# A change to a kernel

A Trainium2 kernel in raw Bass. Each change is traced through the code before it is run; then its result is given, and at the end why.

## The inputs

From the reference program:

~~~python
D_MODEL = 1024
BATCH = 1
SEQ = 512
DEPTH = 2
N_A_LAYERS = DEPTH // 2
N_B_LAYERS = DEPTH - N_A_LAYERS
CONV_WIDTH = 3
N_HEADS = 16
HEAD_DIM = D_MODEL // N_HEADS
N_KV_HEADS = 4
GQA_GROUP = N_HEADS // N_KV_HEADS
CMP_BLOCK = 32
CMP_STRIDE = 16
CMP_HIDDEN = 4 * HEAD_DIM
SEL_BLOCK = 64
SEL_TOP = 16
WINDOW = 512
Q_BLOCK = 128
N_EXPERTS = 16
N_GROUPS = 4
EXPERTS_PER_GROUP = N_EXPERTS // N_GROUPS
TOP_K = 2
D_FF_EXPERT = D_MODEL // 2
ALPHA = (2 * DEPTH) ** 0.25
BETA = (8 * DEPTH) ** -0.25
LN_EPS = 1e-5
NEG = -1e30
FORCE = 1e9
kernel_name = "hybrid_shortconv_nsa_yoco_moe"
_drawn_inputs = setup_inputs
def setup_inputs(seed: int = 0) -> dict:
    key = jax.random.key(seed)
    ks = jax.random.split(key, 24)
    f32 = jnp.float32
    D = D_MODEL
    nrm = lambda k, shape, s: jax.random.normal(k, shape, f32) * s
    gate_pattern = jnp.repeat(jnp.array([0.0, 0.0, 1.0, 0.0, 0.0, 1.0], f32), D)
    return {
        "x": nrm(ks[0], (BATCH, SEQ, D), 1.0),
        "c": nrm(ks[1], (BATCH, D), 1.0),
        "ada_w": nrm(ks[2], (DEPTH, D, 6 * D), 0.1 * D ** -0.5),
        "ada_b": gate_pattern[None, :] + nrm(ks[3], (DEPTH, 6 * D), 0.02),
        "ln_g": 1.0 + nrm(ks[4], (DEPTH, 2, D), 0.02),
        "ln_b": nrm(ks[5], (DEPTH, 2, D), 0.02),
        "conv_w_in": nrm(ks[6], (N_A_LAYERS, D, 3 * D), D ** -0.5),
        "conv_w": nrm(ks[7], (N_A_LAYERS, CONV_WIDTH, D), CONV_WIDTH ** -0.5),
        "conv_b": nrm(ks[8], (N_A_LAYERS, D), 0.02),
        "conv_w_out": nrm(ks[9], (N_A_LAYERS, D, D), BETA * D ** -0.5),
        "w_kv": nrm(ks[10], (D, 6 * N_KV_HEADS * HEAD_DIM), D ** -0.5),
        "cmp_pe": nrm(ks[11], (2, CMP_BLOCK, HEAD_DIM), 0.02),
        "cmp_w1": nrm(ks[12], (2, CMP_BLOCK * HEAD_DIM, CMP_HIDDEN), (CMP_BLOCK * HEAD_DIM) ** -0.5),
        "cmp_b1": nrm(ks[13], (2, CMP_HIDDEN), 0.02),
        "cmp_w2": nrm(ks[14], (2, CMP_HIDDEN, HEAD_DIM), CMP_HIDDEN ** -0.5),
        "cmp_b2": nrm(ks[15], (2, HEAD_DIM), 0.02),
        "w_qg": nrm(ks[16], (N_B_LAYERS, D, N_HEADS * HEAD_DIM + 3 * N_HEADS), D ** -0.5),
        "b_g": nrm(ks[17], (N_B_LAYERS, 3 * N_HEADS), 0.02),
        "w_o": nrm(ks[18], (N_B_LAYERS, N_HEADS * HEAD_DIM, D), BETA * (N_HEADS * HEAD_DIM) ** -0.5),
        "router_w": nrm(ks[19], (D, N_EXPERTS), D ** -0.5),
        "router_bias": nrm(ks[20], (N_EXPERTS,), 0.01),
        "w_gu": nrm(ks[21], (DEPTH, N_EXPERTS, D, 2 * D_FF_EXPERT), D ** -0.5),
        "w_down": nrm(ks[22], (DEPTH, N_EXPERTS, D_FF_EXPERT, D), BETA * D_FF_EXPERT ** -0.5),
    }
def setup_inputs(seed=0):
    import zlib
    import numpy as np
    out = dict(_drawn_inputs(seed))
    spreads = {}
    factors = {'cmp_pe': 13.681, 'cmp_b1': 5.288, 'cmp_b2': 4.704, 'b_g': 26.675}
    for name, (base, spread) in spreads.items():
        noise = np.random.default_rng([zlib.crc32(name.encode()), seed]).standard_normal(out[name].shape)
        drawn = base * np.exp(spread * noise) if base else spread * noise
        out[name] = __import__('jax').numpy.asarray(drawn.astype(out[name].dtype))
    for name, factor in factors.items():
        out[name] = (out[name] * factor).astype(out[name].dtype)
    return out
~~~

## The kernel

This version passes the check below. Parts that the changes do not touch are left out, as marked.

~~~python
from contextlib import ExitStack
import concourse.bass as bass
from concourse import mybir
F32 = mybir.dt.float32
F32R = mybir.dt.float32r
BF16 = mybir.dt.bfloat16
U32 = mybir.dt.uint32
ALU = mybir.AluOpType
ACT = mybir.ActivationFunctionType
AX_X = mybir.AxisListType.X
P = 128
BANK = 512
D = 1024
SEQ = 512
DEPTH = 2
KD = D // P
TT = SEQ // P
NH, HD, NKV = 16, 64, 4
GQA = NH // NKV
NCMP, CMP_STRIDE, CMP_BLOCK = 31, 16, 32
NE, NG, EPG, FF = 16, 4, 4, 512
ALPHA = (2 * DEPTH) ** 0.25
LN_EPS = 1e-5
NEG = -1e30
BLK = 2048
NRAW = 6
NSPLIT = 3
NADA = 4
CAP = 128
LIMIT = CAP
EBLK = 6
SH1, SC1, G1, SH2, SC2, G2 = range(6)
C_CW, C_CB, C_B1, C_B2, C_C, C_PE, C_PES = 0, 24, 32, 36, 37, 45, 77
def hybrid_trunk(nc, x, c, ada_w, ada_b, ln_g, ln_b, conv_w_in, conv_w, conv_b, conv_w_out,
                 w_kv, cmp_pe, cmp_w1, cmp_b1, cmp_w2, cmp_b2, w_qg, b_g, w_o,
                 router_w, router_bias, w_gu, w_down, out, scratch):
    def cols4(w, kh, c0):
        return w.rearrange("(k p) n -> p k n", p=P)[:, 4 * kh:4 * kh + 4, c0:c0 + BANK]
    conv_in = [cols4(conv_w_in[0], kh, part * D + half * BANK)
               for half in range(2) for part in (1, 2, 0) for kh in range(2)]
    conv_out = [cols4(conv_w_out[0], kh, n * BANK) for n in range(2) for kh in range(2)]
    kv = [cols4(w_kv, kh, g * BANK) for g in range(3) for kh in range(2)]
    cmp1 = [cmp_w1[i].rearrange("(k p) n -> p k n", p=P)[:, 8 * kh:8 * kh + 8, :]
            for i in range(2) for kh in range(2)]
    qw = [w_qg[0].rearrange("(k p) n -> p k n", p=P)[:, :, g * 2 * P:(g + 1) * 2 * P] for g in range(NKV)]
    ow = [cols4(w_o[0], kh, n * BANK) for n in range(2) for kh in range(2)]
    B_CONV = 0
    B_COUT = B_CONV + len(conv_in)
    B_MOE = [B_COUT + len(conv_out), 0]
    B_KV = B_MOE[0] + NE * EBLK
    B_CMP = B_KV + len(kv)
    B_Q = B_CMP + len(cmp1)
    B_O = B_Q + len(qw)
    B_MOE[1] = B_O + len(ow)
    B_END = B_MOE[1] + NE * EBLK
    def shape_block(ap, src):
        return ap.rearrange("p (k n) -> p k n", n=src.shape[2])
    with ExitStack() as ctx:
        place = [(nc.sbuf_base + 31) // 32 * 32]
        def region(nbytes):
            at = place[0]
            place[0] += (nbytes + 31) // 32 * 32
            return at
        def at(name, shape, dt, offset):
            return nc.alloc_sbuf_tensor_at(name, shape, dt, offset=offset)
        def new(name, shape, dt):
            n = 1
            for s in shape[1:]:
                n *= s
            return at(name, shape, dt, region(n * (2 if dt == BF16 else 4)))
        def sem(name):
            return ctx.enter_context(nc.semaphore(name))
        class Count:
            pool = {}
            def __init__(self, name, total=0):
                if name not in Count.pool:
                    Count.pool[name] = [sem(name), 0]
                self.sem, self.base = Count.pool[name]
                Count.pool[name][1] += total
            def at(self, value):
                return self.sem, self.base + value
        w_lo_at = place[0]
        raw = new("raw", [P, NRAW, BLK], F32)
        w_lo = at("w_lo", [P, NRAW, BLK], F32R, w_lo_at)
        w_hi_at = place[0]
        w_hi = new("w_hi", [P, NSPLIT, BLK], F32R)
        KB = 1024
        X0 = region(16416)
        U0 = region(32 * KB)
        V0 = region(32 * KB)
        S0 = region(40 * KB + 128)
        A0 = region(12 * KB)
        rows = at("rows", [P, 3, D], F32, A0)
        ident = new("ident", [P, P], F32)
        identb = new("identb", [P, P], BF16)
        ones_col = new("ones_col", [P, 1], F32)
        eps_col = new("eps_col", [P, 1], F32)
        ones_b = new("ones_b", [P, P], BF16)
        before_b = new("before_b", [P, P], BF16)
        small = new("small", [P, P], F32)
        silu_c = new("silu_c", [P, KD], F32)
        ln_stat = new("ln_stat", [P, TT, 12], F32)
        ln_mv = new("ln_mv", [P, TT, 8], F32)
        slots = new("slots", [P, P], F32)
        dec16 = new("dec16", [P, NE], F32)
        dec4 = new("dec4", [P, NG], F32)
        base_e = new("base_e", [P, NE], F32)
        tokc = new("tokc", [P, TT, 2], BF16)
        mod_cols = new("mod_cols", [P, 6, KD], F32)
        acol = new("acol", [P, KD], F32)
        bcol = new("bcol", [P, KD], F32)
        rbias = new("rbias", [P, NE], F32)
        xt = at("xt", [P, TT, D], F32, X0)
        z = at("z", [P, 4, SEQ + 2], F32, X0)
        ct = at("ct", [P, 4, SEQ], F32, X0 + 4 * (SEQ + 2) * 4)
        u_hi = at("u_hi", [P, KD, SEQ], F32R, U0)
        u_lo = at("u_lo", [P, KD, SEQ], F32R, U0 + 16 * KB)
        u_t = at("u_t", [P, KD, SEQ], F32, U0 + 16 * KB)
        v_hi = at("v_hi", [P, KD, SEQ], F32R, V0)
        v_lo = at("v_lo", [P, KD, SEQ], F32R, V0 + 16 * KB)
        ada = at("ada", [P, NADA, D], F32, S0)
        acc = at("acc", [P, 2, D], F32, S0 + 16 * KB)
        bias0 = at("bias0", [P, D], F32, S0 + 24 * KB)
        modrow = at("modrow", [P, D], F32, S0 + 28 * KB)
        ada2 = at("ada2", [P, NADA, D], F32, w_lo_at)
        acc2 = at("acc2", [P, 4, D], F32, X0)
        us = at("us", [P, 2, D], F32, S0 + 32 * KB)
        arow = at("arow", [P, D], F32, S0)
        brow = at("brow", [P, D], F32, S0 + 4 * KB)
        mod_r = at("mod_r", [6 * KD, P], F32, S0 + 21 * KB)
        ytmp = at("ytmp", [P, 2, BANK], F32, S0 + 17 * KB)
        small_rows = at("small_rows", [P, P], F32, U0)
        bank = [ctx.enter_context(nc.psum_tensor(f"bank{i}", [P, BANK], F32)) for i in range(8)]
        raw_in = [sem(f"raw_in{i}") for i in range(NRAW)]
        hi_done, lo_done, blk_used = sem("hi_done"), sem("lo_done"), sem("blk_used")
        x_in = sem("x_in")
        small_clear, small_in, small_t, small_ready = (sem("small_clear"), sem("small_in"),
                                                       sem("small_t"), sem("small_ready"))
        silu_ready = sem("silu_ready")
        const_step, const_v = sem("const_step"), sem("const_v")
        row_in = [sem(f"row_in{i}") for i in range(3)]
        row_used = [sem(f"row_used{i}") for i in range(3)]
        conv_mm = sem("conv_mm")
        dve_step = sem("dve_step")
        x_back = sem("x_back")
        stored = sem("stored")
        x_full = sem("x_full")
        row_plan = []
        for l in range(DEPTH):
            row_plan += [("mod", l, SC1), ("mod", l, SH1), ("mod", l, SC2), ("g", l, 0), ("b", l, 0), ("mod", l, G1),
                         ("mod", l, G2), ("g", l, 1), ("b", l, 1)]
        ROW_SLOT = {("mod", SC1): 1, ("mod", SH1): 2, ("mod", SC2): 0, ("g", 0): 1, ("b", 0): 2, ("mod", G1): 0,
                    ("mod", G2): 0, ("g", 1): 1, ("b", 1): 2}
        mod_order = [(l, v) for l in range(DEPTH) for v in (SC1, SH1, G1, SC2, SH2, G2)]
        R = {k: i for i, k in enumerate(row_plan)}
        def row_slot(key):
            return ROW_SLOT[key[0], key[2]]
        def row_count(key):
            return sum(row_slot(k) == row_slot(key) for k in row_plan[:R[key]])
        def row(key):
            return rows[:, row_slot(key), :]
        def wait_row(eng, key):
            eng.wait_ge(row_in[row_slot(key)], 16 * (row_count(key) + 1))
        def row_free(eng, *keys):
            for key in keys:
                eng.sem_inc(row_used[row_slot(key)], 1)
        def load_block(sp, b, src):
            if b >= NRAW:
                sp.wait_ge(blk_used, b - NRAW + 1)
            sp.dma_start(shape_block(raw[:, b % NRAW, :], src), src).then_inc(raw_in[b % NRAW], 16)
        def split_hi(act, b):
            act.wait_ge(raw_in[b % NRAW], 16 * (b // NRAW + 1))
            if b >= NSPLIT:
                act.wait_ge(blk_used, b - NSPLIT + 1)
            nc.scalar.activation(w_hi[:, b % NSPLIT, :], raw[:, b % NRAW, :], ACT.Copy).then_inc(hi_done, 1)
        def split_lo(dve, b):
            dve.wait_ge(hi_done, b + 1)
            s = b % NRAW
            nc.vector.tensor_tensor(w_lo[:, s, :], raw[:, s, :], w_hi[:, b % NSPLIT, :].bitcast(F32),
                                    ALU.subtract).then_inc(lo_done, 1)
        def mm3(o, lh, ll, rh, rl, start, stop):
            nc.tensor.matmul(o, lh, rl, start=start, stop=False)
            nc.tensor.matmul(o, ll, rh, start=False, stop=False)
            return nc.tensor.matmul(o, lh, rh, start=False, stop=stop)
        def link(eng, count, step, ins):
            ins.then_inc(step, 1)
            count[0] += 1
            eng.wait_ge(step, count[0])
        dve_n = [0]
        def small_loads(eng):
            eng.wait_ge(small_clear, 1)
            half_swap = cmp_pe.rearrange("i (a h) d -> (i a) h d", h=2)
            for dst, src in (
                    (small_rows[C_CW:C_CW + 24, :], conv_w[0].rearrange("w (k p) -> (w k) p", p=P)),
                    (small_rows[C_CB:C_CB + 8, :], conv_b[0].rearrange("(k p) -> k p", p=P)),
                    (small_rows[C_B1:C_B1 + 4, :], cmp_b1.rearrange("i (h p) -> (i h) p", p=P)),
                    (small_rows[C_B2:C_B2 + 1, 0:HD], cmp_b2[0:1, :]),
                    (small_rows[C_C:C_C + KD, :], c[0].rearrange("(k p) -> k p", p=P)),
                    (small_rows[C_PE:C_PE + 32, :], cmp_pe.rearrange("i (a h) d -> (i a) (h d)", h=2)),
                    (small_rows[C_PES:C_PES + 32, 0:HD], half_swap[:, 1, :]),
                    (small_rows[C_PES:C_PES + 32, HD:P], half_swap[:, 0, :])):
                eng.dma_start(dst, src).then_inc(small_in, 16)
        N_SMALL = 8
        def constants(pool):
            nc.gpsimd.memset(ident[:], 0.0).then_inc(const_step, 1)
            nc.gpsimd.memset(ones_b[:], 1.0).then_inc(const_step, 1)
            pool.wait_ge(const_step, 2)
            nc.gpsimd.affine_select(out=ident[:], in_=ident[:], compare_op=ALU.not_equal, fill=1.0, base=0,
                                    pattern=[[-1, P]], channel_multiplier=1).then_inc(const_step, 1)
            nc.gpsimd.affine_select(out=before_b[:], in_=ones_b[:], compare_op=ALU.is_gt, fill=0.0, base=0,
                                    pattern=[[1, P]], channel_multiplier=-1).then_inc(const_step, 1)
            pool.wait_ge(const_step, 4)
            nc.gpsimd.tensor_copy(identb[:], ident[:]).then_inc(const_step, 1)
            def it(dst, pattern, base, mult):
                return nc.gpsimd.iota(dst, pattern=pattern, base=base, channel_multiplier=mult,
                                      allow_small_or_imprecise_dtypes=True)
            it(slots[:], [[1, P]], 0, 0)
            it(dec16[:], [[-1, NE]], NE, 0)
            it(dec4[:], [[-1, NG]], NG, 0)
            it(base_e[:], [[CAP, NE]], 0, 0)
            it(tokc[:, :, 0:1], [[0, TT], [0, 1]], 0, 1)
            it(tokc[:, :, 1:2], [[P, TT], [0, 1]], 0, 0).then_inc(const_step, 1)
        N_CONST = 6
# ... lines 224 to 251 left out
        def mod_store(pool, s, j):
            pool.wait_ge(*s.row_made.at(2 * (j - s.j0 + 1)))
            row_ap = s.row[0:1, (j - s.j0) % s.n_acc, :] if s.bias is None else s.row[0:1, :]
            pool.dma_start(scratch["mods"][j:j + 1, :], row_ap).then_inc(s.stored.sem, 16)
        def mod_stored(pool, j):
            s = ada_a if j < ada_a.j1 else ada_b2
            pool.wait_ge(*s.stored.at(16 * (j - s.j0 + 1 if j < ada_a.j1 else 4)))
# ... lines 259 to 269 left out
        def ada_clear(dve, s, n):
            if n >= s.n_acc:
                dve.wait_ge(*s.stored.at(16 * (n - s.n_acc + 1)))
            nc.vector.memset(s.accs[:, n % s.n_acc, :], 0.0).then_inc(s.cleared.sem, 1)
# ... lines 274 to 308 left out
            def __init__(self, ready=None, banks=(4, 5, 6, 7), split=True):
                self.banks = banks
                self.ready = ready or Count("turn_ready", TT)
                self.turned = Count("turn_turned", 2 * TT)
                self.hi, self.lo = Count("turn_hi", 2 * TT), Count("turn_lo", 2 * TT * split)
# ... lines 314 to 323 left out
        def turn_act(act, s, dst_hi, i):
            for h in range(2):
                n = 2 * i + h
                act.wait_ge(*s.turned.at(n + 1))
                nc.scalar.activation(dst_hi[:, 4 * h:4 * h + 4, i * P:(i + 1) * P],
                                     bank[s.banks[n % 4]][:].rearrange("p (k t) -> p k t", k=4),
                                     ACT.Copy).then_inc(s.hi.sem, 1)
# ... lines 331 to 363 left out
        def turn_dve_cols(dve, s, i):
            t = slice(i * P, (i + 1) * P)
            for h in range(2):
                part = (slice(None), slice(4 * h, 4 * h + 4), t)
                dve.wait_ge(*s.hi.at(2 * i + h + 1))
                nc.vector.tensor_tensor(u_lo[part], u_t[part], u_hi[part].bitcast(F32), ALU.subtract).then_inc(s.lo.sem, 1)
        def turn_dve(dve, s, dst_hi, dst_lo, i):
            for h in range(2):
                n = 2 * i + h
                dve.wait_ge(*s.hi.at(n + 1))
                part = (slice(None), slice(4 * h, 4 * h + 4), slice(i * P, (i + 1) * P))
                nc.vector.tensor_tensor(dst_lo[part], bank[s.banks[n % 4]][:].rearrange("p (k t) -> p k t", k=4),
                                        dst_hi[part].bitcast(F32), ALU.subtract).then_inc(s.lo.sem, 1)
# ... lines 377 to 391 left out
            def __init__(self, l, w):
                self.l, self.w, self.gate = l, w, ("mod", l, (G1, G2)[w])
                (self.stat, self.root, self.coef, self.norm, self.gain, self.done) = (
                    Count("ln_" + n, TT) for n in ("stat", "root", "coef", "norm", "gain", "done"))
        def norm_stats(dve, s, i):
            for h in range(2):
                b = nc.vector.bn_stats(ln_stat[:, i, 6 * h:6 * h + 6], xt[:, i, h * BANK:(h + 1) * BANK])
                b.then_inc(dve_step, 1)
                dve_n[0] += 1
            dve.wait_ge(dve_step, dve_n[0])
            nc.vector.bn_aggr(ln_mv[:, i, 0:2], ln_stat[:, i, :].rearrange("p (a b) -> p a b", b=6)
                              ).then_inc(s.stat.sem, 1)
        def norm_root(act, s, i):
            act.wait_ge(*s.stat.at(i + 1))
            nc.scalar.activation(ln_mv[:, i, 2:3], ln_mv[:, i, 1:2], ACT.Sqrt, bias=eps_col[:, 0:1]
                                 ).then_inc(s.root.sem, 1)
        def norm_coef(dve, s, i):
            dve.wait_ge(*s.root.at(i + 1))
            link(dve, dve_n, dve_step, nc.vector.reciprocal(ln_mv[:, i, 3:4], ln_mv[:, i, 2:3]))
            nc.vector.tensor_scalar(ln_mv[:, i, 4:5], ln_mv[:, i, 0:1], ln_mv[:, i, 3:4], -1.0, ALU.mult,
                                    ALU.mult).then_inc(s.coef.sem, 1)
        def norm_apply(act, s, i):
            act.wait_ge(*s.coef.at(i + 1))
            nc.scalar.activation(xt[:, i, :], xt[:, i, :], ACT.Identity, bias=ln_mv[:, i, 4:5],
                                 scale=ln_mv[:, i, 3:4]).then_inc(s.norm.sem, 1)
# ... lines 417 to 447 left out
            def __init__(self, tag, b0, banks):
                self.banks = banks
                self.b0, self.mm, self.res = b0, Count("proj_mm", 2 * (TT - 1)), Count("proj_gated", 2 * TT)
# ... lines 451 to 488 left out
        N_CIN = len(conv_in)
        MACS_FIRST, MACS_SLOT = 16, 4
        def conv_product(eng, g, m):
            if m < 3:
                eng.wait_ge(conv_mm, 3 * g + m + 1)
            else:
                eng.wait_ge(blk_used, 2 * g + 2)
# ... lines 496 to 515 left out
            def free(n):
                if n == 0:
                    pe.wait_ge(conv_v, 2 * 4)
                    pe.wait_ge(conv_lo, 2 * 4)
                else:
                    pe.wait_ge(*ada_a.row_made.at(16))
# ... lines 522 to 670 left out
        def x_rows_dve(dve, s, i):
            dve.wait_ge(*s.u_made.at(2 * i + 2))
            nc.vector.tensor_tensor(xt[:, i, :], xt[:, i, :], row(("g", s.l, 0)), ALU.mult).then_inc(s.ln0.gain.sem, 1)
            dve.wait_ge(*s.ln0.gain.at(i + 1))
            nc.vector.tensor_tensor(xt[:, i, :], xt[:, i, :], row(("b", s.l, 0)), ALU.add).then_inc(s.ln0.done.sem, 1)
        PAIRS = NE // 2
# ... lines 677 to 746 left out
        def bc(ap, shape, axis):
            return ap.unsqueeze(axis).to_broadcast(shape)
# ... lines 749 to 762 left out
        def cols_pe(pe, s):
            pe.wait_ge(*s.pre_in.at(16 * 9))
            nc.tensor.transpose(bank[s.proj_banks[7]][:, 0:6 * KD], mod_r[:], ident[0:6 * KD, 0:6 * KD]
                                ).then_inc(s.logit.sem, 1)
        def front_pe(pe, s, proj):
            pe.wait_ge(*proj.res.at(TT))
            turn_pe_plain(pe, s.turn, xt[:, 0, :], 0)
            router_pe(pe, s, proj, 0)
            for i in range(1, TT):
                turn_pe_plain(pe, s.turn, xt[:, i, :], i)
                router_pe(pe, s, proj, i)
        def route_dve(dve, s):
            def go(ins):
                link(dve, dve_n, dve_step, ins)
            V = nc.vector
# ... lines 778 to 793 left out
            def first_max(dst, src, dec, shape, c0):
                go(V.tensor_reduce(col[:, c0, :], src, AX_X, ALU.max))
                go(V.tensor_tensor(dst, src, bc(col[:, c0, :], shape, 2), ALU.is_equal))
                go(V.tensor_tensor(dst, dst, bc(dec, shape, 1), ALU.mult))
                go(V.tensor_reduce(col[:, c0, :], dst, AX_X, ALU.max))
                go(V.tensor_tensor(dst, dst, bc(col[:, c0, :], shape, 2), ALU.is_equal))
# ... lines 800 to 818 left out
        def places_dve(dve, s):
            def go(ins):
                link(dve, dve_n, dve_step, ins)
            V = nc.vector
# ... lines 823 to 833 left out
        def pass_rows(dve):
            def go(ins):
                link(dve, dve_n, dve_step, ins)
            V = nc.vector
            go(V.tensor_scalar(prow[:], place[:], 0.0, float(CAP - 1), ALU.max, ALU.min))
            go(V.tensor_tensor(yrow[:], prow[:], base[:], ALU.add))
            go(V.tensor_scalar(prow[:], place[:], 0.0, None, ALU.is_ge))
            go(V.scalar_tensor_tensor(out=prow[:], in0=place[:], scalar=float(LIMIT - 1), in1=prow[:], op0=ALU.is_le,
                                      op1=ALU.mult))
            go(V.tensor_tensor(wpass[:], prow[:], wk[:], ALU.mult))
# ... lines 844 to 855 left out
        def after(eng, semaphore, value):
            if not isinstance(value, int) or value > 0:
                if isinstance(semaphore, Count):
                    semaphore, value = semaphore.at(value)
                eng.wait_ge(semaphore, value)
        def one_hot(dve, s, pair, p):
            after(dve, s.tok_mm, 2 * pair + p - 1)
            shape = [P, TT, P]
            nc.vector.tensor_tensor(oneh[:, p, :, :], bc(slots[:], shape, 1),
                                    bc(posm[:, 2 * pair + p, :], shape, 2), ALU.is_equal).then_inc(s.oh_made.sem, 1)
        def list_pe(pe, s, pair, p):
            pe.wait_ge(*s.oh_made.at(2 * pair + p + 1))
            after(pe, s.tok_made, 2 * pair + p)
            for i in range(TT):
                m = nc.tensor.matmul(bank[7][:, 0:2], oneh[:, p, i, :], tokc[:, i, :], start=(i == 0),
                                     stop=(i == TT - 1))
            m.then_inc(s.tok_mm.sem, 1)
        def list_dve(dve, s, pair, p):
            dve.wait_ge(*s.tok_mm.at(2 * pair + p + 1))
            after(dve, s.xg_in[p], 16 * pair)
            nc.vector.tensor_scalar(tok[:, p, :], bank[7][:, 0:1], bank[7][:, 1:2], None, ALU.add).then_inc(s.tok_made.sem, 1)
        def gather(pool, s, pair, p):
            pool.wait_ge(*s.tok_made.at(2 * pair + p + 1))
            after(pool, s.xg_turned, 2 * pair + p - 1)
            pool.indirect_dma_start(out=xg[:, p, :], out_offset=None, in_=s.u[:, :],
                                    in_offset=bass.IndirectOffsetOnAxis(ap=tok[:, p, :], axis=0)
                                    ).then_inc(s.xg_in[p].sem, 16)
        def rows_pe(pe, s, pair, p):
            pe.wait_ge(*s.xg_in[p].at(16 * pair + 16))
            after(pe, s.xe_lo_made, 2 * pair + p)
            after(pe, s.ht_lo_made, 2 * pair + p - 1)
            pe.wait_ge(*s.tok_made.at(2 * pair + p + 1))
            for k in range(KD):
                m = nc.tensor.transpose(bank[6 + k // 4][:, (k % 4) * P:(k % 4 + 1) * P],
                                        xg[:, p, k * P:(k + 1) * P], ident[:])
            m.then_inc(s.xg_turned.sem, 1)
        def rows_act(act, s, pair, p):
            act.wait_ge(*s.xg_turned.at(2 * pair + p + 1))
            if not isinstance(pair, int) or pair >= 1:
                act.wait_ge(blk_used, s.b0 + EBLK * (2 * pair + p - 2) + 4)
            for h in range(2):
                m = nc.scalar.activation(xe_hi[:, p, 4 * h:4 * h + 4, :],
                                         bank[6 + h][:].rearrange("p (k t) -> p k t", k=4), ACT.Copy)
            m.then_inc(s.xe_hi_made.sem, 1)
        def rows_dve(dve, s, pair, p):
            dve.wait_ge(*s.xe_hi_made.at(2 * pair + p + 1))
            for h in range(2):
                m = nc.vector.tensor_tensor(xe_lo[:, p, 4 * h:4 * h + 4, :],
                                            bank[6 + h][:].rearrange("p (k t) -> p k t", k=4),
                                            xe_hi[:, p, 4 * h:4 * h + 4, :].bitcast(F32), ALU.subtract)
            m.then_inc(s.xe_lo_made.sem, 1)
        def step_block(s, pair, p, i):
            first = s.b0 + 2 + EBLK * p + i
            return (first + 2 * EBLK * pair, first % NRAW, first // NRAW + 2 * EBLK // NRAW * pair,
                    first % NSPLIT)
        def load_part(sp, s, pair, p, i, matrix, e, j):
            b, slot, _, _ = step_block(s, pair, p, i)
            sp.wait_ge(blk_used, b - NRAW + 1)
            sp.dma_start(raw[:, slot, :].rearrange("p (k n) -> p k n", k=2),
                         matrix[s.l, e, j * 2 * P:(j + 1) * 2 * P, :].rearrange("(k p) n -> p k n", p=P)
                         ).then_inc(raw_in[slot], 16)
        def step_load(sp, s, pair, p, first=0, last=False):
            e = 2 * pair + p
            parts = [(w_gu, e, 2), (w_gu, e, 3)]
            if not last:
                parts += [(w_gu, e + 1, 0), (w_gu, e + 1, 1)]
            parts += [(w_down, e, 0), (w_down, e, 1)]
            for i, part in enumerate(parts):
                if i >= first:
                    load_part(sp, s, pair, p, i, *part)
        def step_hi(act, s, pair, p, i):
            b, slot, used, hslot = step_block(s, pair, p, i)
            if not isinstance(b, int) or b < B_END:
                act.wait_ge(raw_in[slot], 16 * used + 16)
                act.wait_ge(blk_used, b - NSPLIT + 1)
                nc.scalar.activation(w_hi[:, hslot, :], raw[:, slot, :], ACT.Copy).then_inc(hi_done, 1)
        def step_lo(dve, s, pair, p, i):
            b, slot, _, hslot = step_block(s, pair, p, i)
            if not isinstance(b, int) or b < B_END:
                dve.wait_ge(hi_done, b + 1)
                nc.vector.tensor_tensor(w_lo[:, slot, :], raw[:, slot, :], w_hi[:, hslot, :].bitcast(F32),
                                        ALU.subtract).then_inc(lo_done, 1)
        def gate_up(pe, s, pair, p, i, q, j):
            b, slot, _, hslot = step_block(s, pair, p, i)
            pe.wait_ge(lo_done, b + 1)
            for kk in range(2):
                k = 2 * j + kk
                for h in range(2):
                    c_ = slice(kk * D + h * FF, kk * D + (h + 1) * FF)
                    m = mm3(bank[2 * q + h][:], xe_hi[:, q, k, :], xe_lo[:, q, k, :], w_hi[:, hslot, c_],
                            w_lo[:, slot, c_], start=(k == 0), stop=(k == KD - 1))
            m.then_inc(blk_used, 1)
        def expert_pe(pe, s, pair, p, last=False):
            e, q = 2 * pair + p, 1 - p
            gate_up(pe, s, pair, p, 0, p, 2)
            if not last:
                rows_pe(pe, s, pair + p, q)
            gate_up(pe, s, pair, p, 1, p, 3)
            if not last:
                pe.wait_ge(*s.xe_lo_made.at(e + 2))
                after(pe, s.h_made, e)
                gate_up(pe, s, pair, p, 2, q, 0)
            if not (isinstance(pair, int) and pair == PAIRS - 1):
                list_pe(pe, s, pair + 1, p)
            if last:
                pe.wait_ge(*s.h_made.at(e))
                pe.wait_ge(*s.oh_made.at(NE + 1))
                for i in range(TT):
                    nc.tensor.transpose(bank[0][:, i * P:(i + 1) * P], woh[:, i, :], ident[:])
            pe.wait_ge(*s.h_made.at(e + 1))
            for k in range(4):
                m = nc.tensor.transpose(bank[6][:, k * P:(k + 1) * P], hh[:, k * P:(k + 1) * P], ident[:])
            m.then_inc(s.h_turned.sem, 1)
            if not last:
                gate_up(pe, s, pair, p, 3, q, 1)
            pe.wait_ge(*s.ht_lo_made.at(e + 1))
            after(pe, s.y_made, e)
            for j in range(2):
                b, slot, _, hslot = step_block(s, pair, p, j + (2 if last else 4))
                pe.wait_ge(lo_done, b + 1)
                for kk in range(2):
                    k = 2 * j + kk
                    for h in range(2):
                        c_ = slice(kk * D + h * BANK, kk * D + (h + 1) * BANK)
                        m = mm3(bank[4 + h][:], ht_hi[:, k, :], ht_lo[:, k, :], w_hi[:, hslot, c_], w_lo[:, slot, c_],
                                start=(k == 0), stop=(k == 3))
                m.then_inc(blk_used, 1)
        def expert_act(act, s, pair, p, last=False):
            e = 2 * pair + p
            if not last:
                rows_act(act, s, pair + p, 1 - p)
            step_hi(act, s, pair, p, 3)
            act.wait_ge(blk_used, s.b0 + EBLK * e + 4)
            after(act, s.h_made, e)
            nc.scalar.activation(sg[:], bank[2 * p][:], ACT.Silu).then_inc(s.sg_made.sem, 1)
            if not last:
                step_hi(act, s, pair, p, 4)
            act.wait_ge(*s.h_turned.at(e + 1))
            nc.scalar.activation(ht_hi[:], bank[6][:].rearrange("p (k t) -> p k t", k=4), ACT.Copy
                                 ).then_inc(s.ht_hi_made.sem, 1)
            if last:
                nc.scalar.activation(woh_t[:], bank[0][:].rearrange("p (i t) -> p i t", t=P), ACT.Copy
                                     ).then_inc(s.end_ready.sem, 1)
                for j in range(2 * TT):
                    m = nc.scalar.activation(dg[:, j, :], ident[:], ACT.Copy, scale=w_far[:, j % 2, j // 2:j // 2 + 1])
                m.then_inc(s.end_ready.sem, 1)
            else:
                for i in range(5, 9):
                    step_hi(act, s, pair, p, i)
            act.wait_ge(blk_used, s.b0 + EBLK * (e + 1) + (0 if last else 2))
            after(act, s.y_out[p], 16 * pair)
            for h in range(2):
                m = nc.scalar.activation(ye[:, p, h * BANK:(h + 1) * BANK], bank[4 + h][:], ACT.Copy)
            m.then_inc(s.y_made.sem, 1)
            if not last:
                act.wait_ge(*s.y_made.at(e + 1))
                act.dma_start(s.y.rearrange("(e t) d -> e t d", t=CAP)[e], ye[:, p, :]).then_inc(s.y_out[p].sem, 16)
        def expert_dve(dve, s, pair, p, last=False):
            e = 2 * pair + p
            if not (isinstance(pair, int) and pair == PAIRS - 1):
                one_hot(dve, s, pair + 1, p)
            if not last:
                rows_dve(dve, s, pair + p, 1 - p)
            else:
                dve.wait_ge(blk_used, s.b0 + EBLK * (NE - 1))
                nc.vector.tensor_tensor(woh[:], oneh[:, 1, :, :], bc(w_end[:], [P, TT, P], 2), ALU.mult
                                        ).then_inc(s.oh_made.sem, 1)
            step_lo(dve, s, pair, p, 3)
            dve.wait_ge(*s.sg_made.at(e + 1))
            after(dve, s.h_turned, e)
            nc.vector.tensor_tensor(hh[:], sg[:], bank[2 * p + 1][:], ALU.mult).then_inc(s.h_made.sem, 1)
            if not last:
                step_lo(dve, s, pair, p, 4)
            dve.wait_ge(*s.ht_hi_made.at(e + 1))
            nc.vector.tensor_tensor(ht_lo[:], bank[6][:].rearrange("p (k t) -> p k t", k=4),
                                    ht_hi[:].bitcast(F32), ALU.subtract).then_inc(s.ht_lo_made.sem, 1)
            if not (isinstance(pair, int) and pair == PAIRS - 1):
                list_dve(dve, s, pair + 1, p)
            if not last:
                for i in range(5, 9):
                    step_lo(dve, s, pair, p, i)
        def begin_pe(pe, s):
            pe.wait_ge(*s.xe_lo_made.at(1))
            gate_up(pe, s, 0, 0, -2, 0, 0)
            gate_up(pe, s, 0, 0, -1, 0, 1)
        def begin_act(act, s):
            step_hi(act, s, 0, 0, 1)
            step_hi(act, s, 0, 0, 2)
        def begin_dve(dve, s):
            step_lo(dve, s, 0, 0, 1)
            step_lo(dve, s, 0, 0, 2)
        def all_experts(eng, body, s):
            body(eng, s, 0, 0)
            body(eng, s, 0, 1)
            with eng.Fori(1, PAIRS - 1) as pair:
                body(eng, s, pair, 0)
                body(eng, s, pair, 1)
            body(eng, s, PAIRS - 1, 0)
            body(eng, s, PAIRS - 1, 1, last=True)
        over_w = at("over_w", [P, KD, D], F32, w_lo_at)
        over_wd = at("over_wd", [P, 4, D], F32, w_lo_at + 32 * KB)
        over_ht = at("over_ht", [P, 4, P], F32, S0 + 16 * KB)
        over_sg = at("over_sg", [P, FF], F32, S0 + 18 * KB)
        over_h = at("over_h", [P, FF], F32, S0 + 20 * KB)
        over_y = at("over_y", [P, TT, D], F32, w_hi_at)
        over_u = u_t
        over_k = at("over_k", [P, NE, TT], F32, S0 + 22 * KB)
        over_tmp = at("over_tmp", [P, TT, NE], F32, S0 + 22 * KB + 512)
        class Over:
            def __init__(self, l):
                (self.weights_in, self.gate_up, self.silu, self.h, self.turned, self.ht, self.down,
                 self.added, self.step) = (
                    sem(f"over{l}_" + n) for n in ("weights_in", "gate_up", "silu", "h", "turned", "ht",
                                                   "down", "added", "step"))
        overs = [Over(l) for l in range(DEPTH)]
        def if_over(eng, s):
            eng.wait_ge(*s.listed.at(3))
            return eng.If(eng.value_load(longest_u[0:1, 0:1], min_val=0, max_val=SEQ) > LIMIT)
        def over_load(sp, s, o, e):
            sp.dma_start(over_w[:], w_gu[s.l, e].rearrange("(k p) n -> p k n", p=P)).then_inc(o.weights_in, 16)
            sp.dma_start(over_wd[:], w_down[s.l, e].rearrange("(k p) n -> p k n", p=P)).then_inc(o.weights_in, 16)
        def over_sp(sp, s):
            o = overs[s.l]
            with if_over(sp, s):
                sp.wait_ge(blk_used, s.b0 + EBLK * NE)
                over_load(sp, s, o, 0)
                with sp.Fori(1, NE) as e:
                    sp.wait_ge(o.down, TT * e)
                    over_load(sp, s, o, e)
        def over_pe(pe, s):
            o = overs[s.l]
            with if_over(pe, s):
                pe.wait_ge(*s.y_made.at(NE))
                with pe.Fori(0, NE) as e:
                    pe.wait_ge(o.weights_in, 32 * e + 32)
                    for i in range(TT):
                        pe.wait_ge(o.added, TT * e + i + 1)
                        for k in range(KD):
                            for h in range(2):
                                m = nc.tensor.matmul(bank[h][:], over_u[:, k, i * P:(i + 1) * P],
                                                     over_w[:, k, h * FF:(h + 1) * FF], start=(k == 0),
                                                     stop=(k == KD - 1))
                        m.then_inc(o.gate_up, 1)
                        pe.wait_ge(o.h, TT * e + i + 1)
                        for k in range(4):
                            m = nc.tensor.transpose(bank[6][:, k * P:(k + 1) * P], over_h[:, k * P:(k + 1) * P],
                                                    ident[:])
                        m.then_inc(o.turned, 1)
                        pe.wait_ge(o.ht, TT * e + i + 1)
                        for k in range(4):
                            for h in range(2):
                                m = nc.tensor.matmul(bank[2 + h][:], over_ht[:, k, :],
                                                     over_wd[:, k, h * BANK:(h + 1) * BANK], start=(k == 0),
                                                     stop=(k == 3))
                        m.then_inc(o.down, 1)
        def over_act(act, s):
            o = overs[s.l]
            with if_over(act, s):
                with act.Fori(0, NE) as e:
                    for i in range(TT):
                        act.wait_ge(o.gate_up, TT * e + i + 1)
                        nc.scalar.activation(over_sg[:], bank[0][:], ACT.Silu).then_inc(o.silu, 1)
                        act.wait_ge(o.turned, TT * e + i + 1)
                        nc.scalar.activation(over_ht[:], bank[6][:].rearrange("p (k t) -> p k t", k=4), ACT.Copy
                                             ).then_inc(o.ht, 1)
        def over_dve(dve, s):
            o, n = overs[s.l], [0]
            def go(ins):
                link(dve, n, o.step, ins)
            V = nc.vector
            with if_over(dve, s):
                dve.wait_ge(blk_used, s.b0 + EBLK * NE)
                go(V.tensor_tensor(over_u[:], over_u[:], bc(acol[:], [P, KD, SEQ], 2), ALU.mult))
                go(V.tensor_tensor(over_u[:], over_u[:], bc(bcol[:], [P, KD, SEQ], 2), ALU.add))
                go(V.tensor_tensor(prow[:], wk[:], wpass[:], ALU.subtract))
                over_k_view = over_k[:].rearrange("p e i -> p i e")
                go(V.tensor_tensor(over_k_view, oh1[:], bc(prow[:, 0, :], [P, TT, NE], 2), ALU.mult))
                go(V.tensor_tensor(over_tmp[:], oh2[:], bc(prow[:, 1, :], [P, TT, NE], 2), ALU.mult))
                go(V.tensor_tensor(over_k_view, over_k_view, over_tmp[:], ALU.add))
                V.memset(over_y[:], 0.0).then_inc(o.added, 1)
                with dve.Fori(0, NE) as e:
                    for i in range(TT):
                        dve.wait_ge(o.silu, TT * e + i + 1)
                        V.tensor_tensor(over_h[:], over_sg[:], bank[1][:], ALU.mult).then_inc(o.h, 1)
                        dve.wait_ge(o.down, TT * e + i + 1)
                        dve.wait_ge(o.added, TT * e + i + 1)
                        for h in range(2):
                            y = over_y[:, i, h * BANK:(h + 1) * BANK]
                            m = V.scalar_tensor_tensor(out=y, in0=bank[2 + h][:], scalar=over_k[:, e, i:i + 1], in1=y,
                                                       op0=ALU.mult, op1=ALU.add)
                        m.then_inc(o.added, 1)
                dve.wait_ge(o.added, TT * NE + 1)
                wait_row(dve, s.ln.gate)
                dve.wait_ge(*s.ln0.done.at(TT))
                for i in range(TT):
                    go(V.tensor_tensor(over_y[:, i, :], over_y[:, i, :], row(s.ln.gate), ALU.mult))
                    go(V.scalar_tensor_tensor(out=xt[:, i, :], in0=over_y[:, i, :], scalar=1.0 / ALPHA,
                                              in1=xt[:, i, :], op0=ALU.mult, op1=ALU.add))
        def moe_sp(sp, s, next_blocks):
            load_part(sp, s, 0, 0, -2, w_gu, 0, 0)
            load_part(sp, s, 0, 0, -1, w_gu, 0, 1)
            load_part(sp, s, 0, 0, 0, w_gu, 0, 2)
            load_part(sp, s, 0, 0, 1, w_gu, 0, 3)
            load_part(sp, s, 0, 0, 2, w_gu, 1, 0)
            load_part(sp, s, 0, 0, 3, w_gu, 1, 1)
            for i in range(TT):
                sp.wait_ge(*s.u_made.at(2 * i + 2))
                sp.dma_start(s.u[i * P:(i + 1) * P, :], us[:, i % 2, :]).then_inc(s.u_out[i % 2].sem, 16)
            step_load(sp, s, 0, 0, first=4)
            step_load(sp, s, 0, 1)
            with sp.Fori(1, PAIRS - 1) as pair:
                step_load(sp, s, pair, 0)
                step_load(sp, s, pair, 1)
            step_load(sp, s, PAIRS - 1, 0)
            step_load(sp, s, PAIRS - 1, 1, last=True)
            over_sp(sp, s)
            for b, src in next_blocks:
                load_block(sp, b, src)
        def moe_pool(pool, s):
            for p in range(2):
                pool.wait_ge(*s.u_out[p].at(32))
            for e in range(NE):
                gather(pool, s, e // 2, e % 2)
                if e == 2:
                    row_load(pool, ("mod", s.l, G2))
                    pool.wait_ge(*s.ln0.done.at(TT))
                    row_free(pool, ("g", s.l, 0), ("b", s.l, 0))
                    row_load(pool, ("g", s.l, 1))
                    row_load(pool, ("b", s.l, 1))
            for p in range(2):
                pool.wait_ge(*s.y_out[p].at(16 * (PAIRS - p)))
            pool.wait_ge(*s.listed.at(2))
            pool.wait_ge(stored, 16 * DEPTH)
            for i in range(TT):
                for k in range(2):
                    pool.indirect_dma_start(out=yg[2 * i + k][:], out_offset=None, in_=s.y[:, :],
                                            in_offset=bass.IndirectOffsetOnAxis(ap=yrow[:, k, i:i + 1], axis=0)
                                            ).then_inc(s.yg_in[i].sem, 16)
            if s.l == 0:
                norm_rows_pool(pool, s.ln, turn_x)
        def moe_act(act, s):
            act.wait_ge(*s.exp_in.at(1))
            nc.scalar.activation(aff[:], aff[:], ACT.Exp).then_inc(s.expd.sem, 1)
            rows_act(act, s, 0, 0)
            begin_act(act, s)
            all_experts(act, expert_act, s)
            over_act(act, s)
            step_hi(act, s, PAIRS - 1, 1, 4)
            for i in range(TT):
                norm_root(act, s.ln, i)
                if s.l == 0:
                    norm_apply(act, s.ln, i)
                    if i >= 1:
                        turn_act_cols(act, turn_x, mod_cols[:, 4, :], mod_cols[:, 5, :], i - 1)
            if s.l == 0:
                turn_act_cols(act, turn_x, mod_cols[:, 4, :], mod_cols[:, 5, :], TT - 1)
            step_hi(act, s, PAIRS - 1, 1, 5)
            step_hi(act, s, PAIRS - 1, 1, 6)
        def moe_dve(dve, s):
            route_dve(dve, s)
            dve.wait_ge(*s.listed.at(1))
            one_hot(dve, s, 0, 0)
            one_hot(dve, s, 0, 1)
            list_dve(dve, s, 0, 0)
            list_dve(dve, s, 0, 1)
            x_rows_dve(dve, s, 0)
            x_rows_dve(dve, s, 1)
            rows_dve(dve, s, 0, 0)
            x_rows_dve(dve, s, 2)
            x_rows_dve(dve, s, 3)
            places_dve(dve, s)
            begin_dve(dve, s)
            all_experts(dve, expert_dve, s)
            over_dve(dve, s)
            step_lo(dve, s, PAIRS - 1, 1, 4)
            wait_row(dve, s.ln.gate)
            for i in range(TT):
                if i >= 1 and s.l == 0:
                    norm_coef(dve, s.ln, i - 1)
                end_residual(dve, s, i)
                norm_stats(dve, s.ln, i)
                if i == TT - 1:
                    row_free(dve, s.ln.gate)
                if s.l == 1:
                    norm_last_dve(dve, s.ln, i)
                elif i >= 2:
                    turn_dve_cols(dve, turn_x, i - 2)
            if s.l == 0:
                norm_coef(dve, s.ln, TT - 1)
                turn_dve_cols(dve, turn_x, TT - 2)
                turn_dve_cols(dve, turn_x, TT - 1)
            step_lo(dve, s, PAIRS - 1, 1, 5)
            step_lo(dve, s, PAIRS - 1, 1, 6)
        def end_residual(dve, s, i):
            dve.wait_ge(*s.comb.at(i + 1))
            y = yg[2 * i]
            for h in range(2):
                c_ = slice(h * BANK, (h + 1) * BANK)
                m = nc.vector.tensor_tensor(y[:, c_], bank[2 * (i % 2) + h][:], row(s.ln.gate)[:, c_], ALU.mult)
            m.then_inc(s.gated.sem, 1)
            dve.wait_ge(*s.gated.at(i + 1))
            nc.vector.scalar_tensor_tensor(out=xt[:, i, :], in0=xt[:, i, :], scalar=ALPHA, in1=y[:], op0=ALU.mult,
                                           op1=ALU.add).then_inc(s.res.sem, 1)
            dve.wait_ge(*s.res.at(i + 1))
        def combine_pe(pe, s, i):
            pe.wait_ge(*s.yg_in[i].at(32))
            if i == 0:
                pe.wait_ge(*s.end_ready.at(2))
            if i >= 2:
                pe.wait_ge(*s.gated.at(i - 1))
            for h in range(2):
                c_ = slice(h * BANK, (h + 1) * BANK)
                o = bank[2 * (i % 2) + h][:]
                nc.tensor.matmul(o, dg[:, 2 * i, :], yg[2 * i][:, c_], start=True, stop=False)
                nc.tensor.matmul(o, dg[:, 2 * i + 1, :], yg[2 * i + 1][:, c_], start=False, stop=False)
            if i == 0:
                pe.wait_ge(*s.y_made.at(NE))
            for h in range(2):
                c_ = slice(h * BANK, (h + 1) * BANK)
                m = nc.tensor.matmul(bank[2 * (i % 2) + h][:], woh_t[:, i, :], ye[:, 1, c_], start=False, stop=True)
            m.then_inc(s.comb.sem, 1)
        def moe_pe(pe, s, proj):
            front_pe(pe, s, proj)
            places_pe(pe, s)
            list_pe(pe, s, 0, 0)
            list_pe(pe, s, 0, 1)
            pe.wait_ge(*s.turn.hi.at(2 * TT))
            pe.wait_ge(*s.tok_made.at(2))
            rows_pe(pe, s, 0, 0)
            begin_pe(pe, s)
            all_experts(pe, expert_pe, s)
            over_pe(pe, s)
            for i in range(TT):
                combine_pe(pe, s, i)
                if s.l == 0 and i >= 1:
                    turn_pe_cols(pe, turn_x, i - 1)
            if s.l == 0:
                turn_pe_cols(pe, turn_x, TT - 1)
        SEL, WIN = 0, 1
        HC = 2
        NC4 = NKV * NCMP
        VW = HD
        vsw = at("vsw", [P, 2, TT, NKV, VW], F32, S0)
        S1 = S0 + (2 * TT * NKV * VW * 4 + 31) // 32 * 32
        kct = at("kct", [P, 4, SEQ], F32, S1)
        fl = at("fl", [P, 16, NC4], F32, S1 + 8 * KB)
        fl_lo = at("fl_lo", [P, 16, NC4], F32R, S1 + 8 * KB)
        fl_hi = at("fl_hi", [P, 16, NC4], F32R, S1 + 16 * KB)
        q2 = at("q2", [P, 2, GQA, SEQ], F32R, S1)
        vo0 = at("vo0", [P, 2, SEQ], F32R, S1 + 16 * KB)
        prob = at("prob", [P, 3, SEQ], F32, S1 + 20 * KB)
# ... lines 1307 to 1317 left out
        def anew(name, shape, dt=F32):
            n = 1
            for s in shape[1:]:
                n *= s
            here = aat[0]
            aat[0] += (n * (2 if dt == BF16 else 4) + 31) // 32 * 32
            return at(name, shape, dt, here)
# ... lines 1325 to 1456 left out
        def flat_act(act, i):
            act.wait_ge(fl_made, i + 1)
            if i:
                act.wait_ge(blk_used, B_CMP + 2)
            nc.scalar.activation(fl_hi[:], fl[:], ACT.Copy).then_inc(fl_hi_made, 1)
        def flat_lo_dve(dve, i):
            dve.wait_ge(fl_hi_made, i + 1)
            nc.vector.tensor_tensor(fl_lo[:], fl[:], fl_hi[:].bitcast(F32), ALU.subtract).then_inc(fl_lo_made, 1)
# ... lines 1465 to 1532 left out
        SCALE = HD ** -0.5
# ... lines 1534 to 1552 left out
        def q_bank(g, c_):
            return bank[7] if g else bank[c_]
# ... lines 1555 to 1576 left out
        def q_heads_dve(dve, g, c_):
            for h in range(2):
                dve.wait_ge(q_hi, 4 * g + 2 * c_ + h + 1)
                part, other = slice(h * HD, (h + 1) * HD), slice((1 - h) * HD, (2 - h) * HD)
                nc.vector.scalar_tensor_tensor(out=q2[other, g % 2, 2 * c_ + h, :], in0=q_bank(g, c_)[part, :],
                                               scalar=SCALE, in1=q2[part, g % 2, 2 * c_ + h, :].bitcast(F32),
                                               op0=ALU.mult, op1=ALU.subtract).then_inc(q_lo, 1)
# ... lines 1584 to 1618 left out
        NUG = 1 + 5 * GQA
        NU = NKV * NUG
        NSG = 1 + 5 * GQA // 2
        NS = NKV * NSG
        PIECES = (((SEL, 3, 0),), ((WIN, 3, 0),), ((SEL, 1, 0), (WIN, 1, 2 * P)),
# ... lines 1624 to 1627 left out
        def unit(u):
            g, j = divmod(u, NUG)
            step = (j - 1) // 2
            return g, step // 5 * 2 + (j - 1) % 2, step % 5, u - g - 1
        def is_cmp(u):
            return u % NUG == 0
        def units_of(s):
            g, j = divmod(s, NSG)
            return [NUG * g] if j == 0 else [NUG * g + 2 * j - 1, NUG * g + 2 * j]
# ... lines 1637 to 1687 left out
        def v_chunk(k, part):
            return vo0[:, part, :] if k == 0 else vo[:, (k - 1) // 2, (k - 1) % 2 * 2 + part, :]
        def o_hi_act(act, pair):
            act.wait_ge(att_v, 5 * pair + 5)
            nc.scalar.activation(v_chunk(pair, 0), bank[5 + pair % 2][:], ACT.Copy).then_inc(att_oh, 1)
        def o_lo_dve(dve, pair):
            dve.wait_ge(att_oh, pair + 1)
            nc.vector.tensor_tensor(v_chunk(pair, 1), bank[5 + pair % 2][:], v_chunk(pair, 0).bitcast(F32), ALU.subtract
                                    ).then_inc(att_olo, 1)
        def pair_ended(s):
            if 0 <= s < NS and s % NSG in (5, 10):
                return [2 * (s // NSG) + s % NSG // 10]
            return []
# ... lines 1701 to 1708 left out
        def mod_half_act(act, n, h):
            act.wait_ge(half_sum, 2 * n + h + 1)
            nc.scalar.activation(acc2[0:1, n, h * BANK:(h + 1) * BANK], bank[7][0:1, :], ACT.Copy
                                 ).then_inc(ada_b2.row_made.sem, 1)
            if h == 1:
                mod_store(act, ada_b2, 8 + n)
        MOD_STEP = 3 * NSG + 2
        O_STEPS = (36, 38, 40)
        def mod_half_at(s):
            i = s - MOD_STEP
            return [(i // 2, i % 2)] if 0 <= i < 8 else []
# ... lines 1720 to 1889 left out
        def att_pe(pe):
            kv_pe(pe)
            compress_pe(pe)
            q_pe(pe)
            attention_pe(pe)
        def att_act(act):
            kv_act(act)
            cmp_act(act)
            q_act(act)
            attention_act(act)
            front_act(act, moes[1], B_O)
        def att_dve(dve):
            kv_dve(dve)
            cmp_dve(dve)
            q_dve(dve)
            attention_dve(dve)
            front_dve(dve, moes[1], wo, B_O, 2)
# ... lines 1907 to 1951 left out
        def _(sp):
# ... lines 1953 to 1959 left out
            for l in range(DEPTH):
                sp.dma_start(scratch[f"y{l}"][(NE - 1) * CAP:NE * CAP, :], x[0, 0:CAP, :]).then_inc(stored, 16)
            sp.wait_ge(conv_lo, 8)
            for i in range(TT):
# ... lines 1964 to 2046 left out
_INS = ['x', 'c', 'ada_w', 'ada_b', 'ln_g', 'ln_b', 'conv_w_in', 'conv_w', 'conv_b', 'conv_w_out', 'w_kv', 'cmp_pe',
        'cmp_w1', 'cmp_b1', 'cmp_w2', 'cmp_b2', 'w_qg', 'b_g', 'w_o', 'router_w', 'router_bias', 'w_gu', 'w_down']
def kernel(**inputs):
# ... lines 2050 to 2054 left out
    for name in _INS:
        a = _np.ascontiguousarray(inputs[name])
        arrays[f"in_{name}_dram"] = a
        args.append(nc.dram_tensor(f"in_{name}_dram", a.shape, F32, kind="ExternalInput").ap())
    out = nc.dram_tensor("out_0_dram", (1, SEQ, D), F32, kind="ExternalOutput").ap()
    scratch = {name: nc.dram_tensor(f"scratch_{name}", shape, F32, kind="Internal").ap() for name, shape in
               (("mods", (6 * DEPTH, D)), ("u0", (SEQ, D)), ("u1", (SEQ, D)),
                ("y0", (NE * CAP, D)), ("y1", (NE * CAP, D)), ("x", (SEQ, D)))}
    hybrid_trunk(nc, *args, out, scratch)
    r = _run(nc, [arrays], core_ids=[0])
    return r.results[0]["out_0_dram"]
~~~

## The check

Each version is built for the chip and then run in the instruction-level simulator with its race detector on. The run must end, and the outputs must be finite and agree with the reference within bounds. A version can fail by a data race, a semaphore race, a deadlock, NaN or inf, wrong values, a read of memory that it has not written, or a refusal by the build. The simulator fills memory that was never written with NaN and refuses most reads of bytes that still belong to an earlier tile.

## Change 1, to the kernel above

~~~diff
--- before.py
+++ after.py
@@ -1068,6 +1068,7 @@
                     sem(f"over{l}_" + n) for n in ("weights_in", "gate_up", "silu", "h", "turned", "ht",
                                                    "down", "added", "step"))
         overs = [Over(l) for l in range(DEPTH)]
+        OVER_STEPS = 6 + 2 * TT
         def if_over(eng, s):
             eng.wait_ge(*s.listed.at(3))
             return eng.If(eng.value_load(longest_u[0:1, 0:1], min_val=0, max_val=SEQ) > LIMIT)
@@ -1082,6 +1083,8 @@
                 with sp.Fori(1, NE) as e:
                     sp.wait_ge(o.down, TT * e)
                     over_load(sp, s, o, e)
+                sp.wait_ge(o.weights_in, 32 * NE)
+                sp.wait_ge(o.down, TT * NE)
         def over_pe(pe, s):
             o = overs[s.l]
             with if_over(pe, s):
@@ -1108,6 +1111,7 @@
                                                      over_wd[:, k, h * BANK:(h + 1) * BANK], start=(k == 0),
                                                      stop=(k == 3))
                         m.then_inc(o.down, 1)
+                pe.wait_ge(o.added, TT * NE + 1)
         def over_act(act, s):
             o = overs[s.l]
             with if_over(act, s):
@@ -1118,6 +1122,7 @@
                         act.wait_ge(o.turned, TT * e + i + 1)
                         nc.scalar.activation(over_ht[:], bank[6][:].rearrange("p (k t) -> p k t", k=4), ACT.Copy
                                              ).then_inc(o.ht, 1)
+                act.wait_ge(o.step, OVER_STEPS)
         def over_dve(dve, s):
             o, n = overs[s.l], [0]
             def go(ins):
~~~

### Trace

1. The diff by hunk.
   - Hunk 1 defines `OVER_STEPS = 6 + 2 * TT`, which is 14 with TT = 4.
   - Hunk 2 (SP, inside the If, after the Fori) waits on `o.weights_in` at 32*16 = 512 and on `o.down` at 4*16 = 64.
   - Hunk 3 (PE, after its Fori) waits on `o.added` at 65.
   - Hunk 4 (ACT, after its Fori) waits on `o.step` at 14.
   - No buffer, bank, semaphore or operand is added.

2. Is 14 the number that `o.step` really reaches? In `over_dve`, `go` links through `o.step` with a fresh `n = [0]`. Before the loop there are six: mult by acol, add of bcol, `prow` subtract, the `over_k_view` product, `over_tmp`, and the sum. The memset uses `then_inc(o.added, 1)`, not step. The Fori body holds no `go`. The tail runs `for i in range(TT)` with two each, so 8. The total is 14, and ACT's wait is met only by the last increment. Each layer has its own `Over` object, so there is no carry between layers.

3. Does `o.weights_in` reach 512? `over_load` makes two DMAs of 16. It is called once with e = 0 and for e = 1..15, so 16 calls give 32*16 = 512. Could the count be met by the wrong completions? Two DMAs share the semaphore, but 512 is the full sum of all of them, so it needs every completion. The Trainium skill's DMA page warns about intermediate counts; this one is final.

4. Does `o.down` reach 64? PE does `m.then_inc(o.down, 1)` once per (e, i): e = 0 gives 1..4, e = 7 gives 29..32, e = 15 gives 61..64. SP inside its loop at e = 15 waits for 60, then loads; the new wait takes 64.

5. Does `o.added` reach 65? The memset gives 1, then each (e, i) gives one: 1 + 64 = 65. PE's last in-loop wait is 4*15 + 3 + 1 = 64, and the new one takes the final increment.

6. Can the new waits form a cycle?
   - PE's loop needs weights_in (SP), added and h (DVE), ht (ACT); each producer's loop precedes any new wait of its own.
   - SP's final wait needs PE's e = 15, which needs only the load SP has already issued.
   - PE's final wait needs DVE's last add, which follows `o.down` 64, already issued by PE.
   - ACT's wait needs DVE's tail. That tail waits for `o.added` 65, then `wait_row(dve, s.ln.gate)` and `s.ln0.done`.

7. Could the gate row depend on something now held behind ACT, PE or SP? `moe_pool` issues `row_load(pool, ("mod", s.l, G2))` at e == 2, before gathers 3 to 15 in Pool's program. Gather 15 raises `xg_in[1]`, which `rows_pe` needs for expert 15. DVE reaching `over_dve` followed `blk_used` at the last expert, so the row load had already been issued. `ln0.done` is raised by `x_rows_dve`, earlier on DVE. No engine is needed from beyond its new wait, so the cycle question closes.

8. What follows each wait on its own engine?
   - SP goes to `load_block`, writing `raw`, which shares `w_lo_at` with `over_w` and `over_wd` (32 + 16 KiB = 48 KiB, all of raw). With `o.down` 64 the last readers have completed before that write.
   - ACT goes to `step_hi`, writing `w_hi`, where `over_y` lies (16 KiB). DVE's last `over_y` read is in the fourteenth step.
   - PE goes to `combine_pe`, writing banks 0 to 3; DVE's last read of banks 2 and 3 raises `o.added` to 65. DVE executes in FIFO order, and the increment sits on the second of the two reads.
   - DVE's following `step_lo` waits `hi_done`, which comes from ACT after step 14; DVE has passed it already.

9. What if the branch is not taken? All the new waits are within `with if_over(...)` at the If's indentation, after the Fori, so they are skipped on every engine alike. Each engine loads the same `longest_u` after `s.listed.at(3)`. No stray wait remains outside that could hang.

10. Is the name bound, and are the waits legal? `OVER_STEPS` is set in `hybrid_trunk` before `over_act` is called. The targets are plain integers on existing semaphores, waited through each engine's own handle with no loop register left over from the ended Fori.

11. Weighing: every final count equals its target exactly (14, 512, 64, 65), and no increment needed lies behind a new wait. The riskiest addition is ACT's wait at `o.step` 14, which a miscount would turn into a hang; it closes by the two `go` calls in the `for i in range(TT)` tail plus the six before the loop. The body of `row_load` is left out, but no changed access rests on it. The forecast is a pass.

Verdict before the run: it passes the check (chance of passing: 95 in 100).

### Result

The version passed the check. It also gave the right result on a Trainium2 chip.

## Why change 1 passed

A near version failed with a data race:

~~~text
RaceCondition: Single-core race (core 0)
WRITE(raw_49) without proper synchronization with prior op WRITE(over_wd_140) that updates over0_weights_in to 512, but this WRITE only waited on over0_weights_in >= 480. Both are SDMA packets (numbered per (queue, engine) ring, over the whole run, in the order their producers registered them): prior is packets on HWDGE queue of SP (qSPDynamicHW) engines 0,1,2,3,4,5,6,7,8,9,10,11,12,13,14,15 (#157 on engine 0); current is packets on HWDGE queue of SP (qSPDynamicHW) engines 0,1,2,3,4,5,6,7,8,9,10,11,12,13,14,15 (#158 on engine 0): same ring (engine 0), but no packet from #157 up to (not includi [cut]
[cut]
~~~

From that version to this one:

~~~diff
--- before.py
+++ after.py
@@ -28,5 +28,5 @@
 NADA = 4
 CAP = 128
-LIMIT = 60
+LIMIT = CAP
 EBLK = 6
 SH1, SC1, G1, SH2, SC2, G2 = range(6)
@@ -1069,4 +1069,5 @@
                                                    "down", "added", "step"))
         overs = [Over(l) for l in range(DEPTH)]
+        OVER_STEPS = 6 + 2 * TT
         def if_over(eng, s):
             eng.wait_ge(*s.listed.at(3))
@@ -1083,4 +1084,6 @@
                     sp.wait_ge(o.down, TT * e)
                     over_load(sp, s, o, e)
+                sp.wait_ge(o.weights_in, 32 * NE)
+                sp.wait_ge(o.down, TT * NE)
         def over_pe(pe, s):
             o = overs[s.l]
@@ -1109,4 +1112,5 @@
                                                      stop=(k == 3))
                         m.then_inc(o.down, 1)
+                pe.wait_ge(o.added, TT * NE + 1)
         def over_act(act, s):
             o = overs[s.l]
@@ -1119,4 +1123,5 @@
                         nc.scalar.activation(over_ht[:], bank[6][:].rearrange("p (k t) -> p k t", k=4), ACT.Copy
                                              ).then_inc(o.ht, 1)
+                act.wait_ge(o.step, OVER_STEPS)
         def over_dve(dve, s):
             o, n = overs[s.l], [0]
~~~

The easiest place to break is SP leaving `over_sp`. Its next work is `load_block` into `raw`, which lies at `w_lo_at` with `over_w` and `over_wd`: 32 + 16 = 48 KiB, all six raw slots.

In the near version the last wait before the final `over_load` is `sp.wait_ge(o.down, TT * e)` with e = 15, so 60. PE reaches 60 after its wait of 32*14 + 32 = 480 on `weights_in`. The last pair of DMAs raises that to 512, and nothing makes SP see it. The message says this: WRITE(raw_49) waited only on >= 480, against the over_wd write that updates to 512. Same queue gives no order between these two writes, by the message and by the Trainium skill's DMA page. The rule for two DMA writes of the same bytes issued by SP is a wait that covers the first one's full completion, directly or through another engine's wait for it.

`sp.wait_ge(o.weights_in, 32 * NE)` supplies 512, and `sp.wait_ge(o.down, TT * NE)` covers PE's last reads.

The versions also differ in `LIMIT`. With 60, the message proves the branch ran. With CAP = 128 it was likely skipped, which would also be what protected the kernel before the change, where the same SP lines stand. The new waits with the branch taken are then not run.

The trace in hindsight. The forecast was right. Steps 3, 4 and 8 answer the near version's race where the branch is taken: 512 and 64 are reachable, and `raw` is rewritten only after the last `over_wd` write and read. Where it is skipped, step 9 decides the pass. Steps 2 and 5 recount correctly: 6 + 8 = 14 and 1 + 64 = 65.

Step 6 is false in "which needs only the load SP has already issued": PE's e = 15 also needs `o.added`, `o.h` and `o.ht` from DVE and ACT. No cycle follows, as ACT's loop precedes its new wait and DVE has no new wait.

Step 9 treats the untaken branch, but no step notes that `LIMIT` is 128, so the pass likely never met the new waits; their counts rest on the code. Step 7 leans on `row_load`, whose body is left out.

To carry over. When a guarded branch loads by DMA into memory that the code after it reloads, check that the issuing engine waits, itself or through the readers' own waits, for the last load's full count, and that it waits for its last readers. Check too whether the test's inputs enter the branch before crediting a pass to those waits.
